# A change to a kernel

A Trainium2 kernel in Tile for eight cores. Each change is traced through the code before it is run; then its result is given, and at the end why.

## The inputs

From the reference program:

~~~python
D_MODEL = 1024
BATCH = 1
SEQ = 256
DEPTH = 2
N_META = 16
Q_BLOCK = 128
ROPE_THETA = 500000.0
RMS_EPS = 1e-6
MLA_HEADS = 8
MLA_NOPE = 64
MLA_ROPE = 32
MLA_V = 64
MLA_Q_RANK = 384
MLA_KV_RANK = 256
DIFF_HEADS = 4
DIFF_DH = 64
DIFF_ROPE = DIFF_DH // 4
D_FF = -(-(8 * D_MODEL) // (3 * 256)) * 256
COL_Q_LAT = MLA_Q_RANK
COL_KV_LAT = MLA_KV_RANK
COL_K_ROPE = MLA_ROPE
COL_DIFF_Q = DIFF_HEADS * 2 * DIFF_DH
COL_DIFF_K = DIFF_HEADS * 2 * DIFF_DH
COL_DIFF_V = DIFF_HEADS * 2 * DIFF_DH
COL_GATE_A = D_MODEL
COL_GATE_B = D_MODEL
IN_COLS = COL_Q_LAT + COL_KV_LAT + COL_K_ROPE + COL_DIFF_Q + COL_DIFF_K + COL_DIFF_V + COL_GATE_A + COL_GATE_B
kernel_name = "hybrid_mla_diffattn_gated_block"
_drawn_inputs = setup_float32
def setup_float32(seed: int = 0) -> dict:
    key = jax.random.key(0)
    ks = jax.random.split(key, 20)
    f32 = jnp.float32
    def w(k, shape, fan_in):
        return jax.random.normal(k, shape, f32) * (fan_in ** -0.5)
    def gain(k, shape):
        return 1.0 + 0.02 * jax.random.normal(k, shape, f32)
    return {
        "x": jax.random.normal(ks[0], (BATCH, SEQ, D_MODEL), f32),
        "meta_tokens": jax.random.normal(ks[1], (N_META, D_MODEL), f32),
        "norm_mix_pre": gain(ks[2], (DEPTH, D_MODEL)),
        "norm_mix_post": gain(ks[3], (DEPTH, D_MODEL)),
        "norm_ffn_pre": gain(ks[4], (DEPTH, D_MODEL)),
        "norm_ffn_post": gain(ks[5], (DEPTH, D_MODEL)),
        "w_in": w(ks[6], (DEPTH, D_MODEL, IN_COLS), D_MODEL),
        "mla_q_norm": gain(ks[7], (DEPTH, MLA_Q_RANK)),
        "mla_kv_norm": gain(ks[8], (DEPTH, MLA_KV_RANK)),
        "mla_w_uq": w(ks[9], (DEPTH, MLA_Q_RANK, MLA_HEADS * (MLA_NOPE + MLA_ROPE)), MLA_Q_RANK),
        "mla_w_ukv": w(ks[10], (DEPTH, MLA_KV_RANK, MLA_HEADS * (MLA_NOPE + MLA_V)), MLA_KV_RANK),
        "w_o_mla": w(ks[11], (DEPTH, MLA_HEADS * MLA_V, D_MODEL), MLA_HEADS * MLA_V),
        "diff_lambda": 0.1 * jax.random.normal(ks[12], (DEPTH, 4, DIFF_DH), f32),
        "diff_subln": gain(ks[13], (DEPTH, 2 * DIFF_DH)),
        "w_o_diff": w(ks[14], (DEPTH, DIFF_HEADS * 2 * DIFF_DH, D_MODEL), DIFF_HEADS * 2 * DIFF_DH),
        "w_out": w(ks[15], (DEPTH, D_MODEL, D_MODEL), D_MODEL),
        "w_gate_up": w(ks[16], (DEPTH, D_MODEL, 2 * D_FF), D_MODEL),
        "w_down": w(ks[17], (DEPTH, D_FF, D_MODEL), D_FF),
    }
def setup_float32(seed=0):
    import zlib
    import numpy as np
    out = dict(_drawn_inputs(seed))
    spreads = {}
    factors = {'norm_ffn_post': 3.379,
     'mla_q_norm': 8.0,
     'mla_kv_norm': 7.302,
     'diff_lambda': 8.0,
     'diff_subln': 7.788}
    for name, (base, spread) in spreads.items():
        noise = np.random.default_rng([zlib.crc32(name.encode()), seed]).standard_normal(out[name].shape)
        drawn = base * np.exp(spread * noise) if base else spread * noise
        out[name] = __import__('jax').numpy.asarray(drawn.astype(out[name].dtype))
    for name, factor in factors.items():
        out[name] = (out[name] * factor).astype(out[name].dtype)
    return out
def setup_inputs():
    return {k: jnp.asarray(v).astype(jnp.bfloat16) for k, v in setup_float32(0).items()}
~~~

## The kernel

This version passes the check below. Parts that the changes do not touch are left out, as marked.

~~~python
import math
import numpy as np
import ml_dtypes
import concourse.bass as bass
from concourse import mybir
F16 = mybir.dt.float16
BF = mybir.dt.bfloat16
F32 = mybir.dt.float32
ACT = mybir.ActivationFunctionType
ALU = mybir.AluOpType
AX = mybir.AxisListType
NCORES = 8
T = 272
TS = 34
D = 1024
NC8 = 8
EPS = 1e-6
# ... lines 18 to 20 left out
KEYS = [(0, 102), (102, 204), (204, 272)]
# ... lines 22 to 26 left out
        "w_down": (None, c, None),
    }
def _rope(length, rot):
# ... lines 30 to 36 stand in the diff
    t = {}
    sel = np.zeros((8, 50, TS), np.float32)
    for r in range(8):
        for i in range(TS):
            tok = TS * r + i
            if r == 0:
                sel[r, (34 + tok) if tok < 16 else (tok - 16), i] = 1
# ... lines 44 to 49 left out
    rotd = np.zeros((128, 128), np.float32)
    for s in range(2):
        for m in range(8):
            rotd[64 * s + m + 8, 64 * s + m] = -1
            rotd[64 * s + m, 64 * s + m + 8] = 1
    rotm = np.zeros((128, 96), np.float32)
    for m in range(16):
# ... lines 57 to 68 stand in the diff
    for s in range(2):
        for hh in range(2):
            rd[64 * s + 8 * hh:64 * s + 8 * hh + 8, 0] = cd.T
            rd[64 * s + 8 * hh:64 * s + 8 * hh + 8, 1] = sd.T
    h[:, :, H_RK:H_RK + 544] = rd.reshape(128, 544)
    rm = np.zeros((128, 2, T))
# ... lines 75 to 95 left out
def kernel(tc, ins, outs):
# ... lines 97 to 101 left out
    tab = {k: nc.inline_tensor(v, name="tab_" + k) for k, v in _tables().items()}
    head = pid // 2
    par = pid % 2
    parv = pidv % 2
    part = pidt % 2
    x0 = nc.s_assert_within(pid * 34 - ((pid + 7) // 8) * 16, 0, 222,
                            skip_runtime_bounds_check_because="0 on core 0, else 34 * pid - 16 with pid <= 7")
    L2 = range(2)
    ENG = mybir.EngineType
    with tc.sbuf_pool(name="persist", bufs=1) as P, \
            tc.sbuf_pool(name="work", bufs=1) as W, \
            tc.psum_pool(name="ps", bufs=8) as PS:
        def psum(dt=F32):
            return PS.tile([128, 512 if dt == F32 else 1024], dt, name="ps_t", tag="p")
        hg = [[P.tile([128, 8, 4, TS], F16, name=f"hg{l}{f}") for f in L2] for l in L2]
        latg = [P.tile([128, 8, 6, TS], F16, name=f"latg{l}") for l in L2]
        gtg = [P.tile([128, 8, 2, TS], F16, name=f"gtg{l}") for l in L2]
        odg = [P.tile([128, 8, TS], F16, name=f"odg{l}") for l in L2]
        oag = [P.tile([128, 4, TS], F16, name=f"oag{l}") for l in L2]
        h2g = [[P.tile([128, 8, 4, TS], F16, name=f"h2g{l}{f}") for f in L2] for l in L2]
        ffg = [[P.tile([128, 8, 4, TS], F16, name=f"ffg{l}{f}") for f in L2] for l in L2]
        fing = P.tile([TS, 8, D], BF, name="fing")
        rT = P.tile([128, 8, TS], F32, name="rT")
        xm = P.tile([50, D], BF, name="xm")
        sel = P.tile([50, TS], BF, name="sel")
        tabb = P.tile([128, B_END], BF, name="tabb")
        tabh = P.tile([128, H_END], F16, name="tabh")
        tabm = P.tile([128, 224], F16, name="tabm")
        ropek = P.tile([96, 2, TS], F16, name="ropek")
        identf = P.tile([128, 128], F32, name="identf")
        growa = P.tile([16, 128], BF, name="growa")
        growb = P.tile([60, 128], BF, name="growb")
        lamr = P.tile([128, 2, 4, 64], BF, name="lamr")
# ... lines 135 to 142 left out
        for i, nm in enumerate(["norm_mix_post", "norm_ffn_pre", "norm_ffn_post"]):
            nc.gpsimd.dma_start(out=growb[16 * i:16 * i + 16, :], in_=ins[nm].rearrange("l (c p) -> (l c) p", p=128))
        nc.gpsimd.dma_start(out=growb[58:60, :], in_=ins["diff_subln"][:, :])
        state = {"gate": None}
        def dma(dst, src):
            i = nc.sync.dma_start(out=dst, in_=src)
            if state["gate"] is not None:
                tc.add_manual_dep(i.ins, state["gate"].ins.name, mybir.DependencyInfo(
                    mybir.DependencyClass.Sync, mybir.DependencyReason.DATA), reason="exchange first")
            return i
        wt = {}
# ... lines 154 to 158 left out
        def load_lat(l):
            w = wtile("lat", [128, 8, 672])
            for f in range(2):
                dma(w[:, 4 * f:4 * f + 4], win(l)[:, 4 * f:4 * f + 4, 0:672])
        def load_df(l, gs):
            if 0 in gs:
                wtile("df", [128, 3, 8, 128])
            for g in gs:
                dma(wt["df"][:, g], win(l)[:, :, bass.ds(head * 128 + (672 + 512 * g), 128)])
        def load_ukv(l):
            dma(wtile("uq", [128, 3, 96])[:], ins["mla_w_uq"][l].rearrange("(k p) n -> p k n", p=128))
            dma(wtile("kv", [128, 2, 128])[:], ins["mla_w_ukv"][l].rearrange("(k p) n -> p k n", p=128))
        def load_gate(l):
            w = wtile("gt", [128, 8, 256])
            dma(w[:], win(l)[:, :, bass.ds(pid * 256 + 2208, 256)])
        def load_wod(l):
            w = wtile("od", [128, 4, D])
            for f in range(2):
                dma(w[:, 2 * f:2 * f + 2], ins["w_o_diff"][l].rearrange("(h d) n -> d h n", d=128)[:, 2 * f:2 * f + 2])
        def load_woa(l):
            w = wtile("oa", [128, 4, D])
            for f in range(2):
                dma(w[:, 2 * f:2 * f + 2], ins["w_o_mla"][l].rearrange("(q a) n -> q a n", a=4)[:, 2 * f:2 * f + 2])
        def load_out(l):
            w = wtile("out", [128, 8, D])
            for f in range(4):
                dma(w[:, 2 * f:2 * f + 2], ins["w_out"][l].rearrange("(k p) n -> p k n", p=128)[:, 2 * f:2 * f + 2])
        def load_gu(l):
            w = wtile("gu", [128, 2, 8, 352])
            src = ins["w_gate_up"][l].rearrange("(k p) n -> p k n", p=128)
            for g in range(2):
                for f in range(2):
                    dma(w[:, g, 4 * f:4 * f + 4], src[:, 4 * f:4 * f + 4, bass.ds(pid * 352 + 2816 * g, 352)])
        def load_dn(l):
            w = wtile("dn", [128, 3, D])
            dma(w[:, 0:2], ins["w_down"][l, 0:256].rearrange("(k p) n -> p k n", p=128))
            dma(w[0:96, 2], ins["w_down"][l, 256:352])
# ... lines 196 to 198 left out
        EPSI = {n * EPS: i for i, n in enumerate([1024, 384, 128])}
        epst = P.tile([128, 4], F32, name="epst")
        for e, i in EPSI.items():
            nc.vector.memset(epst[:, i:i + 1], e)
        onesb = P.tile([128, 128], BF, name="onesb")
        nc.vector.memset(onesb[:], 1.0)
        ones15 = P.tile([128, 128], BF, name="ones15")
        nc.vector.memset(ones15[:], 1.5)
        identb = tabb[:, B_ID:B_ID + 128]
        tri = tabb[:, B_TRI:B_TRI + 102]
# ... lines 209 to 216 stand in the diff
        rm2 = tabh[0:96, H_RM:H_RM + 544].rearrange("p (a t) -> p a t", a=2)
        gains = P.tile([128, 64], F32, name="gains")
        glat = P.tile([128, 2, 5], F32, name="glat")
        gsub = P.tile([128, 2], F32, name="gsub")
        nlam = P.tile([128, 2], F32, name="nlam")
        lam_init = [0.8 - 0.6 * math.exp(-0.3 * l) for l in L2]
        def g(i, l):
            return gains[:, 16 * i + 8 * l:16 * i + 8 * l + 8]
        def bc(ap2, n):
            return ap2.unsqueeze(2).to_broadcast([128, ap2.shape[1], n])
        def bcm(ap2, n):
            return ap2.unsqueeze(1).to_broadcast([ap2.shape[0], n, ap2.shape[1]])
        def twice(ap2):
            return bcm(ap2, 2)
        def late_constants():
# ... lines 232 to 252 left out
        with tc.collective(replica_groups=[list(range(NCORES))], shared_outs=shared, sems=21) as cc:
            sems = list(cc.sems)
            def send(dst, src, rearrange=None, repeat=None, **sizes):
                s = sems.pop(0)
                inc = cc.remote_dma_broadcast_einops(dst, src, remote_sem=s, repeat=repeat, rearrange=rearrange,
                                                     sizes=sizes or None)
                trig = cc.last_trigger
                cc.wait_inc(s, inc, acquire=[dst], expected_ns=2500)
                return getattr(trig, "ins", trig)
# ... lines 262 to 269 stand in the diff
                ss = psum()
                n = sum(a.shape[1] for a in srcs) // width
                i = 0
                sqs = []
                for j, a in enumerate(srcs):
# ... lines 275 to 280 stand in the diff
                                         start=(i == 0), stop=(i == n - 1))
                        i += 1
                return ss
            def rstd(ss, n, name, width=TS):
                r = W.tile([128, width], F32, name="rstd_" + name)
                rsqrt(r[:], ss[:, 0:width], n * EPS)
                return r
            def pre_norm(gi, l):
                ss = sumsq([rT[:].rearrange("p c t -> p (c t)")], "h")
# ... lines 290 to 295 stand in the diff
                h, rg, rs = pre_norm(gi, l)
                for f in range(2):
                    c = slice(4 * f, 4 * f + 4)
                    nc.vector.tensor_tensor(h[:, c], rg[:, c], bcm(rs[:], 4), op=ALU.mult)
                    trig = send(dst[f][:], h[:, c, :], repeat="R p c t -> S p R c t")
                return h, trig
            def add_residual(ps, gi, l):
                ss = sumsq([p[:, 0:136] for p in ps], "m")
                mg = W.tile([128, 8, TS], F32, name="mg")
                for f in range(2):
# ... lines 306 to 422 stand in the diff
                    projq(qp, wdf[:, 0], range(4, 8))
# ... lines 424 to 441 stand in the diff
                                         start=(k == 0), stop=(k == 2))
                    nc.gpsimd.tensor_copy(out=kT[64:96, :].rearrange("p (r t) -> p r t", t=TS), in_=lg[64:96, :, 5, :])
                    for i in range(4):
                        b, s = i // 2, i % 2
                        ext = 136 * (b + 1)
                        lq = qz[:, s, 68 * b:68 * b + 68]
                        sp = psum()
                        nc.tensor.matmul(sp[0:68, ext - 136:ext], lhsT=identb[0:68, 0:68], rhs=mdif, start=True, stop=False)
                        nc.tensor.matmul(sp[0:68, ext - 136:ext], lhsT=lq, rhs=kd[:, ext - 136:ext], start=False, stop=True)
                        if b:
                            nc.tensor.matmul(sp[0:68, 0:136], lhsT=lq, rhs=kd[:, 0:136], start=True, stop=True)
# ... lines 453 to 483 stand in the diff
                            for s in range(2):
                                nc.tensor.matmul(ptp[b][0:68, 68 * c:68 * c + 68],
# ... lines 486 to 521 stand in the diff
                        n = b - a
                        pta = psum()
                        for c in range(i + 1):
                            ca, cb = KEYS[c]
                            nc.tensor.matmul(pta[0:cb - ca, c * n:c * n + n],
                                             lhsT=pa_[0:n, i, ca:cb], rhs=dga[0:n, i, 0:n], start=True, stop=True)
                        nc.vector.tensor_copy(out=ptt[0:102, offs[i]:offs[i] + min(i + 1, 2) * n],
# ... lines 529 to 536 stand in the diff
                            ca, cb = KEYS[c]
                            nc.tensor.matmul(oap[0:64, a:b], lhsT=va[0:cb - ca, c],
                                             rhs=ptt[0:cb - ca, offs[i] + c * n:offs[i] + c * n + n],
                                             start=(c == 0), stop=(c == i))
                    nc.vector.scalar_tensor_tensor(
# ... lines 542 to 573 stand in the diff
                        for a in range(4):
                            nc.tensor.matmul(pas[c // 4][:, c % 4 * TS:c % 4 * TS + TS],
                                             lhsT=wt["oa"][:, a, c * 128:c * 128 + 128],
                                             rhs=oag[l][:, a], start=(a == 0), stop=(a == 3))
                    mix = [psum(), psum()]
                    for f in range(2):
                        c = slice(4 * f, 4 * f + 4)
                        nc.vector.tensor_tensor(ya[:, c], gg[:, c], pas[f][:, 0:136].rearrange(
                            "p (c t) -> p c t", t=TS), op=ALU.mult)
                        nc.vector.tensor_tensor(y[:, c], ya[:, c], yb[:, c], op=ALU.add)
                        for m in range(8):
                            for k in range(4 * f, 4 * f + 4):
# ... lines 586 to 604 stand in the diff
                            nc.tensor.matmul(ps[0:b - a, 0:T], lhsT=wgu[:, g_, k, a:b], rhs=h2l[k // 4][:, :, k % 4, :],
                                             start=(k == 0), stop=(k == 7))
                    gps = [psum() for _ in range(3)]
                    for f in range(2):
                        for m in range(3):
                            gu(gps[m], 0, m, range(4 * f, 4 * f + 4))
# ... lines 611 to 625 left out
                    for f in range(2):
                        fp = W.tile([128, 8, 4, TS], F16, name=f"part{f}")
                        pps = [psum() for _ in range(4)]
                        for ms in ([0, 1], [2]):
                            for c in range(4):
                                for m in ms:
                                    n = MS[m][1] - MS[m][0]
                                    cc_ = (4 * f + c) * 128
                                    nc.tensor.matmul(pps[c][:, 0:T], lhsT=wdn[0:n, m, cc_:cc_ + 128], rhs=fT[0:n, m],
                                                     start=(m == 0), stop=(m == 2))
                        for c in range(4):
                            s_ = pps[c][:, 0:T].rearrange("p (s t) -> p s t", t=TS)
                            if c % 2:
                                last = nc.scalar.copy(out=fp[:, :, c, :], in_=s_)
# ... lines 640 to 664 stand in the diff
~~~

## The check

Each version is built for the chip and then run in the instruction-level simulator with its race detector on. The run must end, and the outputs must be finite and agree with the reference within bounds. A version can fail by a data race, a semaphore race, a deadlock, NaN or inf, wrong values, a read of memory that it has not written, or a refusal by the build. The simulator fills memory that was never written with NaN and refuses most reads of bytes that still belong to an earlier tile. Tile gives a tile its slot at its first write; tiles of one tag take their slots in the order in which the code first writes them, while other ready work may be reordered; a deadlock over slots is found when the kernel is built. The race detector takes semaphore waits and drains, with what follows from them, as order. Queue order serves between TensorE's matmuls and transposes, except in the row-tile case below; on another engine it does not order a compute instruction's write after an earlier compute instruction's read, whatever the distance. It also counts as data races, when nothing orders them, two engines on one PSUM bank and 32-partition quadrant, reads included; two matmuls from different row tiles of one tiling mode into one bank and quadrant; and two Pool instructions in which different Q7 cores both read or both write the same 16 partitions, the cores being counted from each operand's start partition. A wait on an engine's compute instruction covers its earlier compute instructions. Most reads of SBUF or PSUM bytes last written under another tensor's name are refused, padding included.

## Change 1, to the kernel above

~~~diff
--- before.py
+++ after.py
@@ -30,7 +30,7 @@
     inv = 500000.0 ** (-np.arange(0, rot, 2, dtype=np.float64) / rot)
     ang = np.arange(length, dtype=np.float64)[:, None] * inv[None, :]
     return np.cos(ang), np.sin(ang)
-H_ROTD, H_I0, H_I1, H_R0, H_R1, H_RK, H_RQ, H_RM, H_END = np.cumsum([0, 128, 128, 128, 128, 128, 544, 272, 544])
+H_ROTD, H_RK, H_RQ, H_RM, H_END = np.cumsum([0, 128, 544, 272, 544])
 B_ID, B_TRI, B_DIF, B_END = np.cumsum([0, 128, 102, 136])
 def _tables():
     f16, bf = np.float16, ml_dtypes.bfloat16
@@ -57,12 +57,7 @@
         rotm[64 + m + 16, 64 + m] = -1
         rotm[64 + m, 64 + m + 16] = 1
     eye = np.eye(128)
-    low = (np.arange(128) < 64).astype(np.float32)[:, None]
     h[:, :, H_ROTD:H_ROTD + 128] = rotd
-    h[:, :, H_I0:H_I0 + 128] = eye * low
-    h[:, :, H_I1:H_I1 + 128] = eye * (1 - low)
-    h[:, :, H_R0:H_R0 + 128] = rotd * low
-    h[:, :, H_R1:H_R1 + 128] = rotd * (1 - low)
     t["tabm"] = np.concatenate([eye, rotm], 1).astype(f16)
     rd = np.zeros((128, 2, T))
     rd[:, 0] = 1
@@ -209,8 +204,16 @@
         mdif = tabb[0:68, B_DIF:B_DIF + 136]
         identh = tabm[:, 0:128]
         rotd = tabh[:, H_ROTD:H_ROTD + 128]
-        qi = [tabh[:, a:a + 128] for a in (H_I0, H_I1)]
-        qr = [tabh[:, a:a + 128] for a in (H_R0, H_R1)]
+        qhalf = P.tile([128, 2, 2, 128], F16, name="qhalf")
+        nc.gpsimd.memset(qhalf[:], 0.0)
+        qi = [qhalf[:, 0, f] for f in L2]
+        qr = [qhalf[:, 1, f] for f in L2]
+        warm_src = P.tile([128, 512], BF, name="warm_src")
+        nc.vector.memset(warm_src[:], 0.0)
+        def warm(n, cols=512):
+            wp = psum()
+            for _ in range(n):
+                nc.tensor.matmul(wp[:, 0:cols], lhsT=warm_src[:, 0:128], rhs=warm_src[:, 0:cols], start=True, stop=True)
         rotm = tabm[0:96, 128:224]
         rk2 = tabh[:, H_RK:H_RK + 544].rearrange("p (a t) -> p a t", a=2)
         rq2 = tabh[:, H_RQ:H_RQ + 272].rearrange("p (a t) -> p a t", a=2)
@@ -262,8 +265,8 @@
             def rsqrt(dst, src, eps):
                 n = src.shape[1]
                 t = W.tile([128, 136], F32, name="rsq_ln", bufs=2)
-                state["ln"] = nc.scalar.activation(t[:, 0:n], src, ACT.Ln, bias=epst[:, EPSI[eps]:EPSI[eps] + 1])
-                nc.scalar.activation(dst, t[:, 0:n], ACT.Exp, scale=-0.5)
+                nc.scalar.activation(t[:, 0:n], src, ACT.Ln, bias=epst[:, EPSI[eps]:EPSI[eps] + 1])
+                state["ln"] = nc.scalar.activation(dst, t[:, 0:n], ACT.Exp, scale=-0.5)
             def gate_on(i):
                 state["gate"] = i
             def sumsq(srcs, name, width=TS):
@@ -275,6 +278,8 @@
                     sq = W.tile([128, a.shape[1]], BF, name=f"sq_{name}{j}")
                     nc.scalar.activation(sq[:], a, ACT.Square)
                     sqs.append(sq)
+                if name == "m":
+                    warm(1)
                 for sq in sqs:
                     for c in range(sq.shape[1] // width):
                         nc.tensor.matmul(ss[:, 0:width], lhsT=onesb[:], rhs=sq[:, c * width:(c + 1) * width],
@@ -290,6 +295,7 @@
                 rg = W.tile([128, 8, TS], F32, name="rg")
                 nc.vector.tensor_tensor(rg[:], rT[:], bc(g(gi, l), TS), op=ALU.mult)
                 rs = rstd(ss, 1024, "h")
+                warm(1)
                 h = W.tile([128, 8, TS], F16, name="hloc")
                 return h, rg, rs
             def norm_send(gi, l, dst):
@@ -306,117 +312,126 @@
                     nc.vector.tensor_tensor(mg[:, 4 * f:4 * f + 4], ps[f][:, 0:136].rearrange("p (c t) -> p c t", t=TS),
                                             bc(g(gi, l)[:, 4 * f:4 * f + 4], TS), op=ALU.mult)
                 rs = rstd(ss, 1024, "m")
+                warm(4)
                 mn = W.tile([128, 8, TS], F32, name="mn")
                 nc.vector.tensor_tensor(mn[:], mg[:], bcm(rs[:], 8), op=ALU.mult)
                 nc.vector.tensor_tensor(rT[:], rT[:], mn[:], op=ALU.add)
-            xps = psum()
-            for c in range(8):
-                nc.tensor.matmul(xps[:, c * TS:(c + 1) * TS], lhsT=xm[:, c * 128:(c + 1) * 128], rhs=sel[:],
-                                 start=True, stop=True)
-            nc.vector.tensor_copy(out=rT[:].rearrange("p c t -> p (c t)"), in_=xps[:, 0:T])
-            gpa = psum(BF)
-            nc.tensor.transpose(gpa[:, 0:16], growa[:], identb[0:16, 0:16])
-            nc.vector.tensor_scalar(gains[:, 0:16], gpa[:, 0:16], 32.0, None, op0=ALU.mult)
-            for l in L2:
-                h, _ = norm_send(0, l, hg[l])
-                hgl = hg[l]
-                if l == 0:
+            with tc.manual_schedule(engines={ENG.PE, ENG.Activation, ENG.DVE}):
+                warm(6)
+                xps = psum()
+                for c in range(8):
+                    nc.tensor.matmul(xps[:, c * TS:(c + 1) * TS], lhsT=xm[:, c * 128:(c + 1) * 128], rhs=sel[:],
+                                     start=True, stop=True)
+                nc.vector.tensor_copy(out=rT[:].rearrange("p c t -> p (c t)"), in_=xps[:, 0:T])
+                gpa = psum(BF)
+                nc.tensor.transpose(gpa[:, 0:16], growa[:], identb[0:16, 0:16])
+                nc.vector.tensor_scalar(gains[:, 0:16], gpa[:, 0:16], 32.0, None, op0=ALU.mult)
+                warm(1)
+                for l in L2:
+                    h, _ = norm_send(0, l, hg[l])
+                    hgl = hg[l]
+                    if l == 0:
+                        gate_on(state["ln"])
+                        load_df(0, [0, 1])
+                    wlat = wt["lat"]
+                    lp, kp = psum(), psum()
+                    for m in range(5):
+                        for k in range(8):
+                            nc.tensor.matmul(lp[:, m * TS:(m + 1) * TS], lhsT=wlat[:, k, m * 128:(m + 1) * 128],
+                                             rhs=h[:, k], start=(k == 0), stop=(k == 7))
+                    for k in range(8):
+                        nc.tensor.matmul(kp[64:96, 0:TS], lhsT=wlat[:, k, 640:672], rhs=h[:, k],
+                                         start=(k == 0), stop=(k == 7))
+                    if l == 0:
+                        late_constants()
+                    lsq = W.tile([128, 5 * TS], BF, name="lsq")
+                    nc.scalar.activation(lsq[:], lp[:, 0:5 * TS], ACT.Square)
+                    kab = W.tile([96, 2, TS], F16, name="kab")
+                    nc.vector.tensor_tensor(kab[64:96], twice(kp[64:96, 0:TS]), ropek[64:96], op=ALU.mult)
+                    lgn = W.tile([128, 5, TS], F32, name="lgn")
+                    nc.vector.tensor_tensor(lgn[:], lp[:, 0:5 * TS].rearrange("p (c t) -> p c t", t=TS),
+                                            bc(glat[:, l], TS), op=ALU.mult)
+                    lss = psum()
+                    for c in range(3):
+                        nc.tensor.matmul(lss[:, 0:TS], lhsT=onesb[:], rhs=lsq[:, c * TS:(c + 1) * TS],
+                                         start=(c == 0), stop=(c == 2))
+                    for c in range(2):
+                        nc.tensor.matmul(lss[:, TS:2 * TS], lhsT=ones15[:], rhs=lsq[:, (3 + c) * TS:(4 + c) * TS],
+                                         start=(c == 0), stop=(c == 1))
+                    warm(1)
+                    krp = psum()
+                    nc.tensor.matmul(krp[64:96, 0:TS], lhsT=identh[64:96, 64:96], rhs=kab[64:96, 0], start=True, stop=False)
+                    nc.tensor.matmul(krp[64:96, 0:TS], lhsT=rotm[64:96, 64:96], rhs=kab[64:96, 1], start=False, stop=True)
+                    warm(3)
+                    lat = W.tile([128, 6, TS], F16, name="lat")
+                    nc.gpsimd.memset(lat[:, 5, :], 0.0)
+                    rql = W.tile([128, 2 * TS], F32, name="rql")
+                    rsqrt(rql[:], lss[:, 0:2 * TS], 384 * EPS)
+                    nc.scalar.copy(out=lat[64:96, 5], in_=krp[64:96, 0:TS])
+                    nc.vector.tensor_tensor(lat[:, 0:3], lgn[:, 0:3], bcm(rql[:, 0:TS], 3), op=ALU.mult)
+                    nc.vector.tensor_tensor(lat[:, 3:5], lgn[:, 3:5], bcm(rql[:, TS:], 2), op=ALU.mult)
+                    send(latg[l][:], lat[:], repeat="R p c t -> S p R c t")
                     gate_on(state["ln"])
-                    load_df(0, [0, 1])
-                    nc.sync.dma_start(out=tabh[:], in_=tab["tabh"][bass.ds(par, 1)].rearrange("o p f -> (o p) f"))
-                wlat = wt["lat"]
-                lp, kp = psum(), psum()
-                for m in range(5):
-                    for k in range(8):
-                        nc.tensor.matmul(lp[:, m * TS:(m + 1) * TS], lhsT=wlat[:, k, m * 128:(m + 1) * 128],
-                                         rhs=h[:, k], start=(k == 0), stop=(k == 7))
-                for k in range(8):
-                    nc.tensor.matmul(kp[64:96, 0:TS], lhsT=wlat[:, k, 640:672], rhs=h[:, k],
-                                     start=(k == 0), stop=(k == 7))
-                if l == 0:
-                    late_constants()
-                lsq = W.tile([128, 5 * TS], BF, name="lsq")
-                nc.scalar.activation(lsq[:], lp[:, 0:5 * TS], ACT.Square)
-                kab = W.tile([96, 2, TS], F16, name="kab")
-                nc.vector.tensor_tensor(kab[64:96], twice(kp[64:96, 0:TS]), ropek[64:96], op=ALU.mult)
-                lgn = W.tile([128, 5, TS], F32, name="lgn")
-                nc.vector.tensor_tensor(lgn[:], lp[:, 0:5 * TS].rearrange("p (c t) -> p c t", t=TS),
-                                        bc(glat[:, l], TS), op=ALU.mult)
-                lss = psum()
-                for c in range(3):
-                    nc.tensor.matmul(lss[:, 0:TS], lhsT=onesb[:], rhs=lsq[:, c * TS:(c + 1) * TS],
-                                     start=(c == 0), stop=(c == 2))
-                for c in range(2):
-                    nc.tensor.matmul(lss[:, TS:2 * TS], lhsT=ones15[:], rhs=lsq[:, (3 + c) * TS:(4 + c) * TS],
-                                     start=(c == 0), stop=(c == 1))
-                krp = psum()
-                nc.tensor.matmul(krp[64:96, 0:TS], lhsT=identh[64:96, 64:96], rhs=kab[64:96, 0], start=True, stop=False)
-                nc.tensor.matmul(krp[64:96, 0:TS], lhsT=rotm[64:96, 64:96], rhs=kab[64:96, 1], start=False, stop=True)
-                lat = W.tile([128, 6, TS], F16, name="lat")
-                nc.gpsimd.memset(lat[:, 5, :], 0.0)
-                rql = W.tile([128, 2 * TS], F32, name="rql")
-                rsqrt(rql[:], lss[:, 0:2 * TS], 384 * EPS)
-                nc.scalar.copy(out=lat[64:96, 5], in_=krp[64:96, 0:TS])
-                nc.vector.tensor_tensor(lat[:, 0:3], lgn[:, 0:3], bcm(rql[:, 0:TS], 3), op=ALU.mult)
-                nc.vector.tensor_tensor(lat[:, 3:5], lgn[:, 3:5], bcm(rql[:, TS:], 2), op=ALU.mult)
-                send(latg[l][:], lat[:], repeat="R p c t -> S p R c t")
-                gate_on(state["ln"])
-                if l == 0:
-                    load_df(0, [2])
-                    load_ukv(0)
-                    nc.gpsimd.dma_start(out=lamr[:], in_=ins["diff_lambda"].rearrange("l a d -> (l a d)").partition_broadcast(128))
-                    load_gate(0)
-                    load_wod(0)
-                    load_woa(0)
-                    load_out(0)
-                else:
-                    load_woa(1)
-                    load_out(1)
-                wdf, wgt = wt["df"], wt["gt"]
-                def hk(k):
-                    return hgl[k // 4][:, :, k % 4, :]
-                def proj(ps, w, ks):
-                    for k in ks:
-                        nc.tensor.matmul(ps[:, 0:T], lhsT=w[:, k], rhs=hk(k), start=(k == 0), stop=(k == 7))
-                def projq(ps, w, ks):
-                    for k in ks:
-                        nc.tensor.matmul(
-                            ps[:, 0:136], lhsT=w[:, k],
-                            rhs=hgl[k // 4].rearrange("p (i s) c t -> p i s c t", s=2)[:, :, bass.ds(part, 1), k % 4, :],
-                            start=(k == 0), stop=(k == 7))
-                lg = latg[l]
-                nm = W.tile([68, 4], F32, name="nm_d")
-                dn = W.tile([68, 4], F32, name="dn_d")
-                rdn = W.tile([68, 4], F32, name="rdn_d")
-                pe_ = W.tile([68, 4, T], F16, name="pe_d")
-                dg = W.tile([68, 4, 68], F16, name="dg_d")
-                pt = W.tile([68, 6, 68], F16, name="pt_d")
-                qab = W.tile([128, 2, 136], F16, name="qab")
-                kab2 = W.tile([128, 2, T], F16, name="kab2")
-                qz = W.tile([128, 2, 136], F16, name="qz")
-                kd = W.tile([128, T], F16, name="kd")
-                vT = W.tile([128, T], F16, name="vT")
-                vd = W.tile([68, 4, 128], F16, name="vd")
-                gm = W.tile([128, 2, T], F32, name="gm2")
-                gmf = gm[:].rearrange("p j t -> p (j t)")
-                gs = W.tile([128, 8, 2, TS], F16, name="gs")
-                kT = W.tile([128, T], F16, name="kT")
-                qab3 = W.tile([96, 2, T], F16, name="qab3")
-                vaT = W.tile([128, T], F16, name="vaT")
-                qT = W.tile([96, T], F16, name="qT")
-                va = W.tile([128, 3, 64], F16, name="va")
-                nma = W.tile([102, 3], F32, name="nm_a")
-                dna = W.tile([102, 3], F32, name="dn_a")
-                rda = W.tile([102, 3], F32, name="rd_a")
-                pa_ = W.tile([102, 3, T], F16, name="pe_a")
-                dga = W.tile([102, 3, 102], F16, name="dg_a")
-                ptt = W.tile([102, 512], F16, name="pt_a")
-                sqd = W.tile([128, 136], BF, name="sqd")
-                rsd = W.tile([128, 136], F32, name="rsd")
-                oT = W.tile([64, 8, TS], F16, name="oT")
-                od = W.tile([128, 4, 2, TS], F16, name="od")
-                nc.gpsimd.memset(od[:], 0.0)
-                with tc.manual_schedule(engines={ENG.PE, ENG.Activation, ENG.DVE}):
+                    if l == 0:
+                        dma(tabh[:], tab["tabh"][bass.ds(par, 1)].rearrange("o p f -> (o p) f"))
+                        for f in range(2):
+                            p = slice(64 * f, 64 * f + 64)
+                            nc.gpsimd.tensor_copy(out=qi[f][p], in_=identh[p])
+                            nc.gpsimd.tensor_copy(out=qr[f][p], in_=rotd[p])
+                        load_df(0, [2])
+                        load_ukv(0)
+                        dma(lamr[:], ins["diff_lambda"].rearrange("l a d -> (l a d)").partition_broadcast(128))
+                        load_gate(0)
+                        load_wod(0)
+                        load_woa(0)
+                        load_out(0)
+                    else:
+                        load_woa(1)
+                        load_out(1)
+                    wdf, wgt = wt["df"], wt["gt"]
+                    def hk(k):
+                        return hgl[k // 4][:, :, k % 4, :]
+                    def proj(ps, w, ks):
+                        for k in ks:
+                            nc.tensor.matmul(ps[:, 0:T], lhsT=w[:, k], rhs=hk(k), start=(k == 0), stop=(k == 7))
+                    def projq(ps, w, ks):
+                        for k in ks:
+                            nc.tensor.matmul(
+                                ps[:, 0:136], lhsT=w[:, k],
+                                rhs=hgl[k // 4].rearrange("p (i s) c t -> p i s c t", s=2)[:, :, bass.ds(part, 1), k % 4, :],
+                                start=(k == 0), stop=(k == 7))
+                    lg = latg[l]
+                    nm = W.tile([68, 4], F32, name="nm_d")
+                    dn = W.tile([68, 4], F32, name="dn_d")
+                    rdn = W.tile([68, 4], F32, name="rdn_d")
+                    pe_ = W.tile([68, 4, T], F16, name="pe_d")
+                    dg = W.tile([68, 4, 68], F16, name="dg_d")
+                    pt = W.tile([68, 6, 68], F16, name="pt_d")
+                    qab = W.tile([128, 2, 136], F16, name="qab")
+                    kab2 = W.tile([128, 2, T], F16, name="kab2")
+                    qz = W.tile([128, 2, 136], F16, name="qz")
+                    kd = W.tile([128, T], F16, name="kd")
+                    vT = W.tile([128, T], F16, name="vT")
+                    vd = W.tile([68, 4, 128], F16, name="vd")
+                    gm = W.tile([128, 2, T], F32, name="gm2")
+                    gmf = gm[:].rearrange("p j t -> p (j t)")
+                    gs = W.tile([128, 8, 2, TS], F16, name="gs")
+                    kT = W.tile([128, T], F16, name="kT")
+                    qab3 = W.tile([96, 2, T], F16, name="qab3")
+                    vaT = W.tile([128, T], F16, name="vaT")
+                    qT = W.tile([96, T], F16, name="qT")
+                    va = W.tile([128, 3, 64], F16, name="va")
+                    nma = W.tile([102, 3], F32, name="nm_a")
+                    dna = W.tile([102, 3], F32, name="dn_a")
+                    rda = W.tile([102, 3], F32, name="rd_a")
+                    pa_ = W.tile([102, 3, T], F16, name="pe_a")
+                    dga = W.tile([102, 3, 102], F16, name="dg_a")
+                    ptt = W.tile([102, 512], F16, name="pt_a")
+                    sqd = W.tile([128, 136], BF, name="sqd")
+                    rsd = W.tile([128, 136], F32, name="rsd")
+                    oT = W.tile([64, 8, TS], F16, name="oT")
+                    od = W.tile([128, 4, 2, TS], F16, name="od")
+                    nc.gpsimd.memset(od[:], 0.0)
                     qp, kps, vps = psum(), psum(), psum()
                     projq(qp, wdf[:, 0], range(4))
                     proj(kps, wdf[:, 1], range(4))
@@ -424,18 +439,21 @@
                     nc.vector.tensor_tensor(qab[:], twice(qp[:, 0:136]), rq2, op=ALU.mult)
                     proj(kps, wdf[:, 1], range(4, 8))
                     nc.vector.tensor_tensor(kab2[:], twice(kps[:, 0:T]), rk2, op=ALU.mult)
+                    proj(vps, wdf[:, 2], range(2))
                     qzp = psum()
                     for s in range(2):
                         nc.tensor.matmul(qzp[:, 136 * s:136 * s + 136], lhsT=qi[s], rhs=qab[:, 0], start=True, stop=False)
                         nc.tensor.matmul(qzp[:, 136 * s:136 * s + 136], lhsT=qr[s], rhs=qab[:, 1], start=False, stop=True)
                     nc.scalar.copy(out=qz[:].rearrange("p s t -> p (s t)"), in_=qzp[:, 0:272])
-                    proj(vps, wdf[:, 2], range(6))
+                    proj(vps, wdf[:, 2], range(2, 4))
                     kdp = psum()
                     nc.tensor.matmul(kdp[:, 0:T], lhsT=identh, rhs=kab2[:, 0], start=True, stop=False)
                     nc.tensor.matmul(kdp[:, 0:T], lhsT=rotd, rhs=kab2[:, 1], start=False, stop=True)
                     nc.scalar.copy(out=kd[:], in_=kdp[:, 0:T])
-                    proj(vps, wdf[:, 2], range(6, 8))
-                    nc.vector.tensor_copy(out=vT[:], in_=vps[:, 0:T])
+                    proj(vps, wdf[:, 2], range(4, 8))
+                    nc.scalar.copy(out=vT[:], in_=vps[:, 0:T])
+                    if l == 0:
+                        lambdas()
                     qa, ka = psum(), psum()
                     for k in range(3):
                         nc.tensor.matmul(qa[0:96, 0:T], lhsT=wt["uq"][:, k], rhs=lg[:, :, k, :],
@@ -453,31 +471,28 @@
                         nc.vector.tensor_reduce(nm[:, i:i + 1], sp[0:68, 0:ext], axis=AX.X, op=ALU.max, negate=True)
                         nc.scalar.activation(pe_[:, i, 0:ext], sp[0:68, 0:ext], ACT.Exp, bias=nm[:, i:i + 1],
                                              accum_out=dn[:, i:i + 1])
+                        if i == 1:
+                            nc.vector.tensor_tensor(qab3[:], twice(qa[0:96, 0:T]), rm2, op=ALU.mult)
                     for k in range(2):
                         nc.tensor.matmul(ka[:, 0:T], lhsT=wt["kv"][:, k], rhs=lg[:, :, 3 + k, :],
                                          start=(k == 0), stop=(k == 1))
-                    nc.vector.tensor_tensor(qab3[:], twice(qa[0:96, 0:T]), rm2, op=ALU.mult)
                     vtp = psum(F16)
                     for c in range(4):
                         nc.tensor.transpose(vtp[0:68, 128 * c:128 * c + 128], vT[:, 68 * c:68 * c + 68], identh)
-                    gp0 = psum()
-                    proj(gp0, wgt[:, :, 0:128], range(4))
-                    if l == 0:
-                        lambdas()
-                    for b in range(2):
-                        nc.vector.reciprocal(rdn[:, 2 * b:2 * b + 2], dn[:, 2 * b:2 * b + 2])
-                        nc.gpsimd.tensor_scalar(dg[:, 2 * b], identh[0:68, 0:68], rdn[:, 2 * b:2 * b + 1], None, op0=ALU.mult)
-                        nc.vector.tensor_scalar(dg[:, 2 * b + 1], identh[0:68, 0:68], rdn[:, 2 * b + 1:2 * b + 2],
-                                                nlam[0:68, l:l + 1], op0=ALU.mult, op1=ALU.mult)
-                        if b == 0:
-                            nc.vector.tensor_copy(out=vd[:, 0:2], in_=vtp[0:68, 0:256].rearrange("p (c f) -> p c f", c=2))
-                    nc.scalar.copy(out=vaT[64:128, :], in_=ka[64:128, 0:T])
-                    nc.scalar.copy(out=kT[0:64, :], in_=ka[0:64, 0:T])
-                    nc.vector.tensor_copy(out=vd[:, 2:4], in_=vtp[0:68, 256:512].rearrange("p (c f) -> p c f", c=2))
                     qtp = psum()
                     nc.tensor.matmul(qtp[0:96, 0:T], lhsT=identh[0:96, 0:96], rhs=qab3[:, 0], start=True, stop=False)
                     nc.tensor.matmul(qtp[0:96, 0:T], lhsT=rotm, rhs=qab3[:, 1], start=False, stop=True)
                     nc.scalar.copy(out=qT[:], in_=qtp[0:96, 0:T])
+                    nc.scalar.copy(out=kT[0:64, :], in_=ka[0:64, 0:T])
+                    gp0 = psum()
+                    proj(gp0, wgt[:, :, 0:128], range(8))
+                    for b in range(2):
+                        nc.vector.reciprocal(rdn[:, 2 * b:2 * b + 2], dn[:, 2 * b:2 * b + 2])
+                        nc.vector.tensor_scalar(dg[:, 2 * b], identh[0:68, 0:68], rdn[:, 2 * b:2 * b + 1], None, op0=ALU.mult)
+                        nc.vector.tensor_scalar(dg[:, 2 * b + 1], identh[0:68, 0:68], rdn[:, 2 * b + 1:2 * b + 2],
+                                                nlam[0:68, l:l + 1], op0=ALU.mult, op1=ALU.mult)
+                    nc.scalar.copy(out=vd[:, 0:2], in_=vtp[0:68, 0:256].rearrange("p (c f) -> p c f", c=2))
+                    nc.scalar.copy(out=vd[:, 2:4], in_=vtp[0:68, 256:512].rearrange("p (c f) -> p c f", c=2))
                     ptp = [psum(), psum()]
                     for b in range(2):
                         for c in range(2 * b + 2):
@@ -486,36 +501,45 @@
                                                  lhsT=pe_[:, 2 * b + s, 68 * c:68 * c + 68], rhs=dg[:, 2 * b + s],
                                                  start=(s == 0), stop=(s == 1))
                     nc.vector.tensor_copy(out=pt[:, 0:2].rearrange("p c t -> p (c t)"), in_=ptp[0][0:68, 0:136])
-                    nc.vector.tensor_copy(out=pt[:, 2:6].rearrange("p c t -> p (c t)"), in_=ptp[1][0:68, 0:272])
-                    vtp2 = psum(F16)
-                    for c, (a, b) in enumerate(KEYS):
-                        nc.tensor.transpose(vtp2[0:b - a, 64 * c:64 * c + 64], vaT[64:128, a:b], identh[64:128, 64:128])
+                    sps = []
                     for i, (a, b) in enumerate(KEYS):
                         n = b - a
                         sp = psum()
+                        sps.append(sp)
                         nc.tensor.matmul(sp[0:n, a:b], lhsT=identb[0:n, 0:n], rhs=tri[0:n, 0:n], start=True, stop=False)
                         nc.tensor.matmul(sp[0:n, a:b], lhsT=qT[:, a:b], rhs=kT[0:96, a:b], start=False, stop=True)
                         if a:
                             nc.tensor.matmul(sp[0:n, 0:a], lhsT=qT[:, a:b], rhs=kT[0:96, 0:a], start=True, stop=True)
-                        nc.vector.tensor_reduce(nma[0:n, i:i + 1], sp[0:n, 0:b], axis=AX.X, op=ALU.max, negate=True)
-                        nc.scalar.activation(pa_[0:n, i, 0:b], sp[0:n, 0:b], ACT.Exp, bias=nma[0:n, i:i + 1],
-                                             accum_out=dna[0:n, i:i + 1])
+                    nc.vector.tensor_copy(out=pt[:, 2:6].rearrange("p c t -> p (c t)"), in_=ptp[1][0:68, 0:272])
+                    nc.scalar.copy(out=vaT[64:128, :], in_=ka[64:128, 0:T])
                     odp = psum()
                     for b in range(2):
                         for c in range(2 * b + 2):
                             nc.tensor.matmul(odp[:, 68 * b:68 * b + 68], lhsT=vd[:, c], rhs=pt[:, 2 * b + c],
                                              start=(c == 0), stop=(c == 2 * b + 1))
-                    nc.scalar.activation(sqd[:], odp[:, 0:136], ACT.Square)
+                    for i, (a, b) in enumerate(KEYS):
+                        n, sp = b - a, sps[i]
+                        nc.vector.tensor_reduce(nma[0:n, i:i + 1], sp[0:n, 0:b], axis=AX.X, op=ALU.max, negate=True)
+                        nc.scalar.activation(pa_[0:n, i, 0:b], sp[0:n, 0:b], ACT.Exp, bias=nma[0:n, i:i + 1],
+                                             accum_out=dna[0:n, i:i + 1])
+                        if i == 0:
+                            nc.scalar.activation(sqd[:], odp[:, 0:136], ACT.Square)
+                    vtp2 = psum(F16)
+                    for c, (a, b) in enumerate(KEYS):
+                        nc.tensor.transpose(vtp2[0:b - a, 64 * c:64 * c + 64], vaT[64:128, a:b], identh[64:128, 64:128])
+                    gp1 = psum()
+                    proj(gp1, wgt[:, :, 128:256], range(4))
+                    ssd = psum()
+                    nc.tensor.matmul(ssd[:, 0:136], lhsT=onesb[:], rhs=sqd[:], start=True, stop=True)
+                    proj(gp1, wgt[:, :, 128:256], range(4, 8))
+                    rsqrt(rsd[:], ssd[:, 0:136], 128 * EPS)
                     nc.vector.tensor_copy(out=va[0:102, 0:2], in_=vtp2[0:102, 0:128].rearrange("p (c f) -> p c f", c=2))
                     nc.vector.tensor_copy(out=va[0:68, 2], in_=vtp2[0:68, 128:192])
-                    proj(gp0, wgt[:, :, 0:128], range(4, 8))
-                    ssd = psum()
-                    nc.tensor.matmul(ssd[:, 0:136], lhsT=onesb[:], rhs=sqd[:], start=True, stop=True)
-                    rsqrt(rsd[:], ssd[:, 0:136], 128 * EPS)
                     for i, (a, b) in enumerate(KEYS):
                         n = b - a
                         nc.vector.reciprocal(rda[0:n, i:i + 1], dna[0:n, i:i + 1])
                         nc.vector.tensor_scalar(dga[0:n, i, 0:n], identh[0:n, 0:n], rda[0:n, i:i + 1], None, op0=ALU.mult)
+                    nc.vector.tensor_scalar(gm[:, 0], gp0[:, 0:T], -44.0, None, op0=ALU.max)
                     offs = [0, 102, 306]
                     oap = psum()
                     for i, (a, b) in enumerate(KEYS):
@@ -529,8 +553,6 @@
                                               in_=pta[0:102, 0:min(i + 1, 2) * n])
                         if i == 2:
                             nc.scalar.copy(out=ptt[0:68, 442:510], in_=pta[0:68, 136:204])
-                    gp1 = psum()
-                    proj(gp1, wgt[:, :, 128:256], range(8))
                     for i, (a, b) in enumerate(KEYS):
                         n = b - a
                         for c in range(i + 1):
@@ -542,32 +564,30 @@
                         od[:, :, bass.ds(parv, 1), :], odp[:, 0:136].rearrange("p (i t) -> p i t", t=TS), gsub[:, l:l + 1],
                         rsd[:].rearrange("p (i t) -> p i t", t=TS), op0=ALU.mult, op1=ALU.mult)
                     send(odg[l][:], od[:].rearrange("p i s t -> p (i s) t"), rearrange="R p S t -> S p R t")
-                    last = nc.vector.tensor_copy(out=oT[:].rearrange("p s t -> p (s t)"), in_=oap[0:64, 0:T])
-                    send(oag[l][:], oT[:], rearrange="R (p a) S t -> S (R p) a t", a=4)
-                    nc.vector.tensor_scalar(gm[:, 0], gp0[:, 0:T], -44.0, None, op0=ALU.max)
                     nc.vector.tensor_scalar(gm[:, 1], gp1[:, 0:T], -44.0, None, op0=ALU.max)
                     nc.scalar.activation(gmf, gmf, ACT.Exp, scale=-1.0)
                     nc.scalar.activation(gmf, gmf, ACT.Ln, bias=1.0)
-                    nc.scalar.activation(gs[:].rearrange("p s j t -> p j s t"),
-                                         gm[:].rearrange("p j (s t) -> p j s t", t=TS), ACT.Exp, scale=-1.0)
+                    last = nc.scalar.activation(gs[:].rearrange("p s j t -> p j s t"),
+                                                gm[:].rearrange("p j (s t) -> p j s t", t=TS), ACT.Exp, scale=-1.0)
+                    nc.vector.tensor_copy(out=oT[:].rearrange("p s t -> p (s t)"), in_=oap[0:64, 0:T])
+                    send(oag[l][:], oT[:], rearrange="R (p a) S t -> S (R p) a t", a=4)
                     send(gtg[l][:], gs[:], rearrange="R p S j t -> S p R j t")
-                gate_on(last)
-                load_gu(l)
-                load_dn(l)
-                if l == 1:
-                    dma(identf[:], tab["identf"][:, :])
-                gg = gtg[l][:].rearrange("p r j t -> p (r j) t")
-                ods = W.tile([128, 4, TS], F16, name="ods")
-                nc.vector.tensor_tensor(ods[:], odg[l][:, 0::2, :], odg[l][:, 1::2, :], op=ALU.add)
-                pb = psum()
-                for c in range(8):
-                    for hd in range(4):
-                        nc.tensor.matmul(pb[:, c * TS:c * TS + TS], lhsT=wt["od"][:, hd, c * 128:c * 128 + 128],
-                                         rhs=ods[:, hd], start=(hd == 0), stop=(hd == 3))
-                yb = W.tile([128, 8, TS], F32, name="yb")
-                ya = W.tile([128, 8, TS], F32, name="ya")
-                y = W.tile([128, 8, TS], F16, name="y")
-                with tc.manual_schedule(engines={ENG.PE, ENG.DVE}):
+                    gate_on(last)
+                    load_gu(l)
+                    load_dn(l)
+                    if l == 1:
+                        dma(identf[:], tab["identf"][:, :])
+                    gg = gtg[l][:].rearrange("p r j t -> p (r j) t")
+                    ods = W.tile([128, 4, TS], F16, name="ods")
+                    nc.vector.tensor_tensor(ods[:], odg[l][:, 0::2, :], odg[l][:, 1::2, :], op=ALU.add)
+                    pb = psum()
+                    for c in range(8):
+                        for hd in range(4):
+                            nc.tensor.matmul(pb[:, c * TS:c * TS + TS], lhsT=wt["od"][:, hd, c * 128:c * 128 + 128],
+                                             rhs=ods[:, hd], start=(hd == 0), stop=(hd == 3))
+                    yb = W.tile([128, 8, TS], F32, name="yb")
+                    ya = W.tile([128, 8, TS], F32, name="ya")
+                    y = W.tile([128, 8, TS], F16, name="y")
                     nc.vector.tensor_tensor(yb[:], gg[:, 8:16], pb[:, 0:T].rearrange("p (c t) -> p c t", t=TS), op=ALU.mult)
                     pas = [psum(), psum()]
                     for c in range(8):
@@ -586,19 +606,19 @@
                                 nc.tensor.matmul(mix[m // 4][:, m % 4 * TS:m % 4 * TS + TS],
                                                  lhsT=wt["out"][:, k, m * 128:m * 128 + 128],
                                                  rhs=y[:, k], start=(k == 0 and m % 4 == 0), stop=(k == 7 and m % 4 == 3))
-                add_residual(mix, 1, l)
-                norm_send(2, l, h2g[l])
-                if l == 0:
-                    gate_on(state["ln"])
-                    load_lat(1)
-                    load_df(1, [0, 1, 2])
-                    load_ukv(1)
-                h2l = h2g[l]
-                wgu, wdn = wt["gu"], wt["dn"]
-                fT = W.tile([128, 3, T], F16, name="fT")
-                MS = [(0, 128), (128, 256), (256, 352)]
-                sgs = []
-                with tc.manual_schedule(engines={ENG.PE, ENG.Activation, ENG.DVE}):
+                    add_residual(mix, 1, l)
+                    norm_send(2, l, h2g[l])
+                    if l == 0:
+                        gate_on(state["ln"])
+                        load_lat(1)
+                        load_df(1, [0, 1, 2])
+                        load_ukv(1)
+                    h2l = h2g[l]
+                    warm(3)
+                    wgu, wdn = wt["gu"], wt["dn"]
+                    fT = W.tile([128, 3, T], F16, name="fT")
+                    MS = [(0, 128), (128, 256), (256, 352)]
+                    sgs = []
                     def gu(ps, g_, m, ks):
                         a, b = MS[m]
                         for k in ks:
@@ -640,25 +660,22 @@
                             else:
                                 nc.vector.tensor_copy(out=fp[:, :, c, :], in_=s_)
                         send(ffg[l][f][:], fp[:], rearrange="R p S c t -> S p R c t")
-                if l == 0:
-                    gate_on(last)
-                    load_gate(1)
-                    load_wod(1)
-                fs = [psum(), psum()]
-                for f in range(2):
-                    for r in range(8):
-                        nc.tensor.matmul(fs[f][:, 0:136], lhsT=identh,
-                                         rhs=ffg[l][f][:, r].rearrange("p c t -> p (c t)"), start=(r == 0), stop=(r == 7))
-                add_residual(fs, 3, l)
-            fin = P.tile([TS, D], BF, name="fin")
-            for hf in range(2):
-                tp = psum()
-                for c in range(4):
-                    nc.tensor.transpose(tp[0:TS, c * 128:(c + 1) * 128], rT[:, hf * 4 + c, :], identf[:])
-                if hf:
-                    nc.scalar.copy(out=fin[:, 512:1024], in_=tp[0:TS, :])
-                else:
-                    nc.vector.tensor_copy(out=fin[:, 0:512], in_=tp[0:TS, :])
-            send(fing[:], fin[:], repeat="R p f -> S p R f")
+                    if l == 0:
+                        gate_on(last)
+                        load_gate(1)
+                        load_wod(1)
+                    fs = [psum(), psum()]
+                    for f in range(2):
+                        for r in range(8):
+                            nc.tensor.matmul(fs[f][:, 0:136], lhsT=identh,
+                                             rhs=ffg[l][f][:, r].rearrange("p c t -> p (c t)"), start=(r == 0), stop=(r == 7))
+                    add_residual(fs, 3, l)
+                fin = P.tile([TS, D], BF, name="fin")
+                tp = [psum(), psum()]
+                for c in range(8):
+                    nc.tensor.transpose(tp[c // 4][0:TS, c % 4 * 128:c % 4 * 128 + 128], rT[:, c, :], identf[:])
+                nc.vector.tensor_copy(out=fin[:, 0:512], in_=tp[0][0:TS, :])
+                nc.scalar.copy(out=fin[:, 512:1024], in_=tp[1][0:TS, :])
+                send(fing[:], fin[:], repeat="R p f -> S p R f")
             nc.sync.dma_start(out=out[0, 18:256, :].rearrange("(r t) f -> t r f", t=TS), in_=fing[:, 1:8, :])
             nc.scalar.dma_start(out=out[0, 0:18, :], in_=fing[16:34, 0, :])
~~~

### Trace

1. Hunks in order.
 - Table offsets drop I0/I1/R0/R1, and `_tables` drops their fills.
 - `qhalf` (SBUF, f16) replaces them, zeroed on Pool. `warm_src` is new in SBUF, and `warm(n)` uses tag `p`.
 - `state["ln"]` becomes the Exp rather than the Ln.
 - `sumsq`, `pre_norm` and `add_residual` gain `warm` calls.
 - One `manual_schedule` over PE, Activation and DVE now spans everything up to the last `send`.
 - The `tabh` and `lamr` loads go through `dma()`, and Pool copies fill `qi`/`qr`.
 - Attention is reordered: `vps` pieces, `lambdas()`, `qab3`, `qtp`, `gp0`, `sps`, `odp`, `gp1`. `dg`, `vT` and `vd` change engine.
 - `last` is now the gs Exp. The tail uses two `tp` tiles.

2. Table offsets. `np.cumsum([0, 128, 544, 272, 544])` gives 0, 128, 672, 944, 1488 for five names. `rk2` takes 128 to 672, `rq2` 672 to 944 and `rm2` 944 to 1488, and every visible fill uses the same names. The line allocating `h` is left out. Space: `tabh` loses 4·128·2 = 1024 bytes, while `qhalf` and `warm_src` add 1024 each. Growth is small.

3. Does `qi`/`qr` hold the old values? The old `qi[0]` was `eye * low`, rows 0–63 of the identity with the rest zero. The new one zeroes all of `qhalf`, then for f=0 copies `identh[0:64]` into rows 0–63, and for f=1 copies rows 64–127. `qr[f]` does the same from `rotd`, which is `tabh[:, 0:128]`. The `dma(tabh[:], ...)` line stands in the code ahead of these copies, so Tile sees the write before the read. `identh` is `tabm`, in its own tile. All operands are f16 in SBUF, legal for Pool. The fill happens only at l == 0, and `qhalf` is persistent. The values match.

4. Pool cores on `qhalf`: can the memset and the copy collide? The memset starts at partition 0, so cores 4–7 write partitions 64–127. `tensor_copy(out=qi[1][p], ...)` starts at 64, so by the check's counting cores 0–3 write those same partitions. Queue order is not enough here: the Trainium skill's GPSIMD page says consecutive Pool instructions are no barrier between cores and that a completion wait is needed. The two overlap in bytes under one tile, so this is a tracked write-after-write, and Tile generates the semaphores for tracked dependencies. Among the four copies, the f=0 pair uses cores 0–3 on partitions 0–63 and the f=1 pair cores 0–3 on 64–127, so no partition has two owners. Against the memsets of `lat` and `od` the bytes differ; the kept `kT[64:96, :]` copy stands beside full-height memsets in the same way. This stays the least certain place, since the wait is emitted by the builder and not printed.

5. PE reading `qhalf`: `qzp` matmuls use `qi[s]` and `qr[s]`, and the copies precede them in code order, a cross-engine dependency.

6. Gate cycles. `tabh`, `df`, `ukv`, `lamr` and the rest wait on the `rql` Exp. That Exp needs `lss` and `epst`, neither of which comes from those loads. `ropek` and `rotm` come from separate tiles. `load_gu` waits on the gs Exp, which needs `gp0` and `gp1`, hence `gt`, loaded earlier. At l = 1, `gt` comes from `load_gate(1)`, gated on an FFN copy of l = 0. No cycle. `lamr` on sync is bf16 to bf16, so HWDGE needs no cast. Left-out `late_constants` and `lambdas` bodies cannot be checked for a `tabh` read; the printed users all come after the load.

7. Warm tiles. `warm_src` is zeroed whole by DVE first. Each `wp` has no reader, so its slot goes to a later PE writer in queue order. `krp` follows `warm(1)` and uses row tile 64–95 while warm uses all 128 rows: different tiling modes, not two row tiles of one mode. In `sumsq`, `ss = psum()` is called before `warm(1)` but first written after it; slots go at first write, so nothing is held.

8. Eight PSUM slots under fixed order: can PE wait for a reader that sits behind PE? Start of attention: `qp`, `kps`, `vps`, `qzp`, `kdp`, at most five, each with a reader that needs only earlier PE work.
 - Scores: `qa`, four `sp`, `ka`, `vtp` is seven. DVE runs `nm0, nm1, qab3, nm2, nm3`; all need only `qa` and the `sp` tiles, which PE wrote before.
 - `qtp`, `gp0`, `ptp` ×2: with `ka` and `vtp` six, as the `sp` tiles drain.
 - Three `sps`: `ka`, `gp0`, two `ptp`, three `sps` is seven once `qT`, `kT` and `vd` copies pass on ACT, none depending on later PE work. `odp` makes eight, and its operands already require the `pt` copies that free `ptp`.

9. Later part of attention. `vtp2`, `gp1`, `ssd` with `gp0`, `odp` and three `sps` are eight at worst. ACT runs exp0, `sqd`, exp1, exp2; `sqd` needs `odp`, which PE issued before `vtp2`. `oap` and the `pta` tiles then follow with `gp0` freed by `gm[:, 0]` and `vtp2` by `va`; the DVE order `va`, `dga`, `gm`, `pta` copies never needs a later matmul. The mixing stage holds `pb`, two `pas`, two `mix`: five. FFN tiles keep their previous order. No slot cycle.

10. Accumulation pieces. `vps` runs k = 0–1, 2–3, 4–7: start once at 0, stop at 7, own bank. `gp1` runs 0–3, then 4–7 round `ssd`, again in separate banks. `gp0` runs 0–7. `first_mm` clears only its own bank, as the Trainium skill's PSUM page states, so the interleaving keeps the sums.

11. Moved engines. `vd` and `vT` copies read PSUM on ACT into f16 SBUF, legal. `dg[:, 2b]` moves to DVE on SBUF operands. Every write of `pt`, `vd`, `kT`, `vaT` and `nlam` stands before its reader. `gm` is clamped in both halves before the Exp over `gmf`.

12. Exchanges and tail. Sends number ten per layer plus `fing`: 21, equal to `sems=21`. `oag` is still sent before its reader on every core. `tp[0]` is read by DVE and `tp[1]` by ACT, so no bank is shared.

13. Weighing: the forecast is a pass. The riskiest new access is the Pool copy into `qhalf[64:128]` after the memset, closed by the byte overlap that Tile tracks; next is the slot order, counted at no more than eight with every reader ahead.

Verdict before the run: it passes the check (chance of passing: 73 in 100).

### Result

The version passed the check.

## Why change 1 passed

A near version read memory that it had not written, or went out of bounds:

~~~text
concourse.bass_interp.WorkerFailure: Worker process crashed during simulation: 3 (exit code 1), 4 (exit code 1), 5 (exit code 1), 7 (exit code 1), 8 (exit code 1)
Worker 3 raised RuntimeError: Attempt to read data for sbuf tensor tabh_134 (id: 31) accessed memory that's uninitialized
(The other workers' errors are in this exception's `raised`, and on stderr.)
~~~

From that version to this one:

~~~diff
--- before.py
+++ after.py
@@ -345,8 +345,4 @@
                     if l == 0:
                         late_constants()
-                        for f in range(2):
-                            p = slice(64 * f, 64 * f + 64)
-                            nc.gpsimd.tensor_copy(out=qi[f][p], in_=identh[p])
-                            nc.gpsimd.tensor_copy(out=qr[f][p], in_=rotd[p])
                     lsq = W.tile([128, 5 * TS], BF, name="lsq")
                     nc.scalar.activation(lsq[:], lp[:, 0:5 * TS], ACT.Square)
@@ -379,4 +375,8 @@
                     if l == 0:
                         dma(tabh[:], tab["tabh"][bass.ds(par, 1)].rearrange("o p f -> (o p) f"))
+                        for f in range(2):
+                            p = slice(64 * f, 64 * f + 64)
+                            nc.gpsimd.tensor_copy(out=qi[f][p], in_=identh[p])
+                            nc.gpsimd.tensor_copy(out=qr[f][p], in_=rotd[p])
                         load_df(0, [2])
                         load_ukv(0)
~~~

The place that could most easily break is the new fill of `qhalf`. `nc.gpsimd.tensor_copy(out=qr[f][p], in_=rotd[p])` reads `rotd`, which is `tabh[:, H_ROTD:H_ROTD + 128]`, and the only printed write of `tabh` is `dma(tabh[:], tab["tabh"]...)`. That load now stands directly above the copies, so Tile records a read after a write and makes the Pool copy wait for the DMA.

The near version had the four copies after `late_constants()`, above the load. There the `rotd` read came before any printed write, so no dependency could hold it back. Its message fits: "Attempt to read data for sbuf tensor tabh_134 (id: 31) accessed memory that's uninitialized". It names the tensor but not the instruction. The blame is near certain, since only these copies moved and `rotd` is the only part of `tabh` they read; `identh` lies in `tabm`.

The rule comes from the code and the message: Tile orders a read behind writes traced earlier, so writer-first source order decides. The other open place, the whole-tile memset of `qhalf` before the copies, overlaps in bytes and is likewise a tracked pair. The PE matmuls on `qi[s]` and `qr[s]` follow both.

The trace in hindsight. One detail is off: step 6 has all of `df` wait on the `rql` Exp, but `load_df(0, [0, 1])` runs under the earlier gate, the Exp of `pre_norm`, and only `load_df(0, [2])` waits on `rql`; its finding of no cycle still stands. Step 3 decided it: the `tabh` load stands ahead of the copies. Recounted: the offsets end at 1488; `tabh` shrinks by 1024 bytes while `qhalf` and `warm_src` take 1024 each; ten sends per layer plus one make 21; step 9's worst count is eight tiles.

Step 4 rested on builder waits that are not printed and, for the `lat` and `od` memsets, partly on older code; the pass shows only that the simulator accepts these Pool pairs, and settles nothing for the chip. Steps 2 and 6 left the allocation of `h` and the bodies of `late_constants` and `lambdas` open; the run found no fault there. It also shows that the slot order of steps 8 and 9 does not deadlock, though not the exact counts.

To carry over. When a change builds a tile on chip from a slice of a loaded table, find which tensor each source name is a view of, and check that the load of that tensor stands above the copies in the code; Tile can only order a read behind a write it has already traced.
